# A change to a kernel

A Trainium2 kernel in Tile. Each change is traced through the code before it is run; then its result is given, and at the end why.

## The inputs

From the reference program:

~~~python
D_MODEL = 1024
BATCH = 1
SEQ = 256
DEPTH = 1
HEAD_DIM = 64
ROT_DIM = HEAD_DIM // 4
ROPE_THETA = 500000.0
QBLK = 128
DA_HEADS = 4
DA_V_DIM = 2 * HEAD_DIM
DA_QK_W = DA_HEADS * 2 * HEAD_DIM
DA_V_W = DA_HEADS * DA_V_DIM
DIL_PAIRS = ((128, 1), (512, 4), (2048, 16))
DIL_GROUPS = len(DIL_PAIRS)
DIL_HEADS = 8
DIL_W = DIL_HEADS * HEAD_DIM
IN_COLS = 2 * DA_QK_W + DA_V_W + 3 * DIL_GROUPS * DIL_W + 2 * D_MODEL
N_EXPERTS = 32
TOP_K = 4
D_FF = D_MODEL
SWIGLU_ALPHA = 1.702
SWIGLU_LIMIT = 7.0
MOE_BLK = 128
DN_ALPHA = (2 * DEPTH) ** 0.25
DN_BETA = (8 * DEPTH) ** -0.25
EPS = 1e-5
kernel_name = "hybrid_diffattn_dilated_moe_deepnorm"
_drawn_inputs = setup_inputs
def setup_inputs(seed: int = 0) -> dict:
    key = jax.random.key(seed)
    ks = jax.random.split(key, 24)
    f32 = jnp.float32
    L = DEPTH
    def nrm(k, shape, scale):
        return jax.random.normal(k, shape, f32) * scale
    return {
        "x": nrm(ks[0], (BATCH, SEQ, D_MODEL), 1.0),
        "w_in": nrm(ks[1], (L, D_MODEL, IN_COLS), D_MODEL ** -0.5),
        "b_gate": nrm(ks[2], (L, 2 * D_MODEL), 0.02),
        "lam_q1": nrm(ks[3], (L, HEAD_DIM), 0.1),
        "lam_k1": nrm(ks[4], (L, HEAD_DIM), 0.1),
        "lam_q2": nrm(ks[5], (L, HEAD_DIM), 0.1),
        "lam_k2": nrm(ks[6], (L, HEAD_DIM), 0.1),
        "subln_g": 1.0 + nrm(ks[7], (L, DA_V_DIM), 0.02),
        "w_oa": nrm(ks[8], (L, DA_V_W, D_MODEL), DA_V_W ** -0.5),
        "w_ob": nrm(ks[9], (L, DIL_W, D_MODEL), DIL_W ** -0.5),
        "w_o": nrm(ks[10], (L, D_MODEL, D_MODEL), DN_BETA * D_MODEL ** -0.5),
        "ln1_g": 1.0 + nrm(ks[11], (L, D_MODEL), 0.02),
        "ln1_b": nrm(ks[12], (L, D_MODEL), 0.02),
        "w_router": nrm(ks[13], (L, D_MODEL, N_EXPERTS), D_MODEL ** -0.5),
        "b_router": nrm(ks[14], (L, N_EXPERTS), 0.01),
        "w_gu": nrm(ks[15], (L, N_EXPERTS, D_MODEL, 2 * D_FF), D_MODEL ** -0.5),
        "b_gu": nrm(ks[16], (L, N_EXPERTS, 2 * D_FF), 0.02),
        "w_down": nrm(ks[17], (L, N_EXPERTS, D_FF, D_MODEL), DN_BETA * D_FF ** -0.5),
        "b_down": nrm(ks[18], (L, N_EXPERTS, D_MODEL), 0.02),
        "ln2_g": 1.0 + nrm(ks[19], (L, D_MODEL), 0.02),
        "ln2_b": nrm(ks[20], (L, D_MODEL), 0.02),
    }
def setup_inputs(seed=0):
    import zlib
    import numpy as np
    out = dict(_drawn_inputs(seed))
    spreads = {}
    factors = {'b_gate': 7.744,
     'lam_q1': 4.492,
     'lam_k1': 3.65,
     'lam_q2': 8.0,
     'subln_g': 5.358,
     'b_router': 4.492,
     'b_gu': 8.0,
     'b_down': 6.44,
     'ln2_g': 2.835,
     'ln2_b': 2.949}
    for name, (base, spread) in spreads.items():
        noise = np.random.default_rng([zlib.crc32(name.encode()), seed]).standard_normal(out[name].shape)
        drawn = base * np.exp(spread * noise) if base else spread * noise
        out[name] = __import__('jax').numpy.asarray(drawn.astype(out[name].dtype))
    for name, factor in factors.items():
        out[name] = (out[name] * factor).astype(out[name].dtype)
    return out
~~~

## The kernel

This version passes the check below. Parts that the changes do not touch are left out, as marked.

~~~python
from contextlib import ExitStack
import concourse.bass as bass
import concourse.tile as tile
from concourse import mybir
from concourse._compat import with_exitstack
F32 = mybir.dt.float32
F32R = mybir.dt.float32r
BF = mybir.dt.bfloat16
I32 = mybir.dt.int32
U32 = mybir.dt.uint32
AF = mybir.ActivationFunctionType
OP = mybir.AluOpType
AX = mybir.AxisListType
PSUM = bass.MemoryType.PSUM
T = 256
D = 1024
NE = 32
ALPHA = 2.0 ** 0.25
# ... lines 19 to 21 left out
TWO = {6: 2, 12: 3, 18: 4, 24: 5}
SCHED = [(0, 1), (1, 1)]
for _i in range(2, NE):
    SCHED.append((TWO[_i], 2) if _i in TWO else (_i + 4 - sum(p < _i for p in TWO), 1))
NST = 2
LATE = 20
AHEAD, PITCH = 3, 11
PARTS = (1, 4, 7, 8, 9, 11, 12)
FILLS = [(5, 6, 1), (7, 6, 1), (11, 7, 2), (12, 3, 2), (13, 2, 2), (13, 6, 1), (15, 3, 1), (18, 2, 2), (18, 5, 3), (18, 7, 2)]
DIL = [(9, 5, "s00"), (9, 7, "s01"), (10, 0, "n00"), (10, 1, "s10"), (10, 2, "n01"), (10, 3, "s11"), (10, 4, "t0"),
       (10, 5, "n10", "u0"), (10, 6, "s20"), (10, 7, "n11"), (11, 0, "t1"), (11, 1, "u1", "s21"), (11, 2, "n20"),
       (11, 3, "s30"), (11, 4, "n21"), (11, 5, "s31"), (11, 6, "n30"), (11, 7, "n31"), (12, 2, "o0"), (12, 3, "t2"),
# ... lines 34 to 42 stand in the diff
def layer(ctx: ExitStack, tc: tile.TileContext, x_tok, x_t, wmix, b_gate, lam, subln, ln, lnc, w_r, b_r, *rest):
    nc = tc.nc
    EW, (b_down, consts, first, masks, out) = rest[:12], rest[12:]
    def bcast(ap):
        return bass.AP(tensor=ap.tensor, offset=ap.offset, ap=[[0, 128]] + [list(a) for a in ap.ap])
    cp = ctx.enter_context(tc.tile_pool(name="cp", bufs=1, side="left"))
    ringa = ctx.enter_context(tc.tile_pool(name="ringa", bufs=6, side="left"))
    xp = ctx.enter_context(tc.tile_pool(name="xp", bufs=1, side="right"))
    gp = ctx.enter_context(tc.tile_pool(name="gp", bufs=1, side="right"))
    xt = ringa.tile([128, 8, T], F32, tag="slot", name="xt")
    chunk0 = [ringa.tile([128, 2064], F32, tag="slot", name="w") for _ in range(2)]
    for k0, k1 in ((0, 1), (1, 2), (2, 4), (4, 6), (6, 8)):
        nc.sync.dma_start(xt[:, k0:k1], x_t[:, k0:k1])
        nc.sync.dma_start(chunk0[k0 // 4][:, k0 % 4 * 512:(k0 % 4 + k1 - k0) * 512], wmix[0, :, k0 * 512:k1 * 512])
    x1 = xp.tile([128, 2, D], F32)
    def wchunk(i):
        if i == 0:
            return chunk0
        w = [ringa.tile([128, 2064], F32, tag="slot", name="w") for _ in range(2)]
# ... lines 62 to 65 left out
    cst = cp.tile([128, NCONST], F32)
    nc.sync.dma_start(cst, consts)
    ident = cst[:, C_ID:C_ID + 128]
    mhalf = cst[:, C_NH:C_NH + 1]
    lrow = cp.tile([32, 128], F32)
    nc.sync.dma_start(lrow, ln)
    tri = cp.tile([128, 128], BF)
    ones = cp.tile([128, 128], BF)
    man = ctx.enter_context(tc.manual_schedule())
    nc.vector.memset(ones, 1.0)
    mix = ExitStack()
    att = ExitStack()
    mp = mix.enter_context(tc.tile_pool(name="mp", bufs=1, side="right"))
    ws = mix.enter_context(tc.tile_pool(name="ws", bufs=4, side="right"))
# ... lines 80 to 82 left out
    sc = att2.enter_context(tc.tile_pool(name="sc", bufs=2, side="right"))
    ps1s = ExitStack()
    ps1 = ps1s.enter_context(tc.tile_pool(name="ps1", bufs=1, space=PSUM))
    cs1 = ap.tile([128, NFIRST], F32)
    nc.sync.dma_start(cs1, first)
    msk = ap.tile([128, 896], F32)
    nc.sync.dma_start(msk, masks)
    lamt = ap.tile([128, 4, 64], F32, name="lamt")
    slg = ap.tile([128, 128], F32, name="slg")
    nc.sync.dma_start(lamt.rearrange("p a d -> p (a d)"), bcast(lam))
    nc.sync.dma_start(slg, bcast(subln))
    def small(shape, name):
        return ws.tile(shape, F32, name=name, bufs=1)
    wr = small([128, 8, NE], "wr")
    brow = small([128, NE], "brow")
    csr = small([128, NE], "csr")
    wrg = small([128, 8, NE], "wrg")
# ... lines 100 to 106 stand in the diff
    def split(h, l, src):
# ... lines 108 to 115 stand in the diff
        f()
        for d in waiting:
            d[0] -= 1
        due = [d for d in waiting if d[0] <= 0]
        waiting[:] = [d for d in waiting if d[0] > 0]
        for d in due:
            d[1]()
    def later(delay, f):
        waiting.append([delay, f])
    def drain():
        while waiting:
# ... lines 127 to 131 left out
    parts, made = {}, [0]
    def fresh():
        h = ws.tile([128, 512], F32R, tag="wh", name="wh")
        l = ws.tile([128, 512], F32R, tag="wl", name="wl")
        return h, l
    def ahead(n):
        while made[0] < min(n, len(SEQ)):
# ... lines 139 to 142 left out
            if (i, c) == (19, 0):
                if k % 2 == 0:
                    w3.append(gp.tile([128, 2, 2, 512], F32R, tag=f"g{2 + k // 2}", name="w3"))
                hl = w3[-1][:, k % 2, 0], w3[-1][:, k % 2, 1]
            else:
                hl = fresh()
            if i < 16:
                src = wch[i][k // 4][:, k % 4 * 512:k % 4 * 512 + 512]
            else:
                src = wch[i][k // 2][:, k % 2 * 1024 + c * 512:k % 2 * 1024 + c * 512 + 512]
            split(*hl, src)
            parts[i, k, c] = hl
    w3 = []
    def tile_of(x, t):
        return x[..., t * 128:t * 128 + 128]
    def turn_of(x, t):
        return x[:, t:T:2]
    def classes(x):
# ... lines 161 to 169 stand in the diff
        if s_ == (1 if p else 5) and p + 2 < len(CH):
            wch[CH[p + 2]] = wchunk(CH[p + 2])
        ahead(8 * p + s_ + 1 + AHEAD)
        def f():
            for t in range(2):
                three(acc[t], ah, al, parts[i, k, c], ka, t, first, last, of)
        step(f)
        for hook in hooks.get((p, s_), ()):
            hook()
    hooks = {}
    def at(p, s_, f):
        hooks.setdefault((p, s_), []).append(f)
    def proj(i, of=turn_of):
        acc = [ps1.tile([128, 512], F32, tag="acc", name="acc", bufs=4) for _ in range(2)]
        for k in range(8):
            run(i, k, 0, acc, xh, xl, k, k == 0, k == 7, of)
        return acc
    def proj_qk(i):
        acc = proj(i)
        stage[0] += 1
        q = qs[:, stage[0] % 2]
        for t in range(2):
            nc.scalar.copy(q[:, t], acc[t])
        qv = q.rearrange("p t (h e) -> p t h e", e=64)
        qT = ap.tile([128, 4, T], F32, tag="qkT", name="qT", bufs=6)
        def flip(t):
            p = ps1.tile([128, 4, 128], F32, tag="tp", name="tp", bufs=2)
            for c in range(4):
                nc.tensor.transpose(p[:, c], q[:, t, c * 128:c * 128 + 128], ident)
            nc.vector.tensor_copy(qT[:, :, t * 128:t * 128 + 128], p)
        for t in range(2):
            ra = ap.tile([128, 8, 16], F32, tag="ra", name="ra", bufs=2)
            rb = ap.tile([128, 8, 16], F32, tag="rb", name="rb", bufs=2)
            cc = cs1[:, C_CC + 16 * t:C_CC + 16 * t + 16][:, None, :].to_broadcast([128, 8, 16])
            s0 = cs1[:, C_SS + 16 * t:C_SS + 16 * t + 8][:, None, :].to_broadcast([128, 8, 8])
            s1 = cs1[:, C_SS + 16 * t + 8:C_SS + 16 * t + 16][:, None, :].to_broadcast([128, 8, 8])
# ... lines 206 to 208 left out
            nc.gpsimd.tensor_tensor(qv[:, t, :, 0:16], ra, rb, op=OP.add)
            later(3 + 2 * t, lambda t=t: flip(t))
        return qT
    def proj_v(i):
        acc = proj(i)
        v = vs[:, i > 2]
        for t in range(2):
            nc.scalar.copy(v[:, t], acc[t])
        return v
    def proj_vc(i, g):
        acc = proj(i, tile_of)
        for t in range(2):
            for u in range(2):
                def out(t=t, u=u):
                    nc.scalar.copy(vc[g * 64:g * 64 + 64, 2 * t + u], acc[t][u * 64:u * 64 + 64])
# ... lines 224 to 233 left out
    def lambdas():
        scr = ap.tile([128, 64], F32, tag="ya", name="scr", bufs=2)
        for j in range(2):
            nc.vector.tensor_tensor_reduce(scr, lamt[:, 2 * j], lamt[:, 2 * j + 1], scale=1.0, scalar=0.0,
                                           op0=OP.mult, op1=OP.add, accum_out=lsum[:, j:j + 1])
        nc.scalar.activation(lsum[:, 0:2], lsum[:, 0:2], AF.Exp)
        nc.vector.tensor_scalar(lsum[:, 2:3], lsum[:, 0:1], lsum[:, 1:2], LAMBDA_INIT, op0=OP.subtract, op1=OP.add)
        nc.vector.tensor_scalar(neglam, lsum[:, 2:3], -1.0, None, op0=OP.mult)
        nc.vector.tensor_scalar(slg, slg, 1.0 - LAMBDA_INIT, None, op0=OP.mult)
        nc.vector.tensor_copy(tri, cs1[:, C_TRI:C_TRI + 128])
    def head(h):
        e = sc.tile([128, 2, 384], F32, tag="e", name="e", bufs=2)
        st = sc.tile([128, 16], F32, tag="st", name="st")
        of, MASK = (slice(0, 128), slice(128, 384)), (msk[:, 256:384], msk[:, 0:256])
        def scores(c):
            s = ps1.tile([128, 384], F32, tag="s", name="s", bufs=2)
            rs = slice(c * 64, c * 64 + 64)
            for t in range(2):
                nc.tensor.matmul(s[:, of[t]], tile_of(qa[rs, h], t), ka[rs, h, 0:128 + 128 * t], start=True, stop=True)
            for t in range(2):
                i = 2 * c + t
                nc.vector.tensor_tensor_reduce(e[:, c, of[t]], s[:, of[t]], MASK[t], scale=1.0, scalar=-3e38,
                                               op0=OP.add, op1=OP.max, accum_out=st[:, i:i + 1])
            nc.vector.tensor_scalar(st[:, 4 + 2 * c:6 + 2 * c], st[:, 2 * c:2 * c + 2], -0.125, None, op0=OP.mult)
            for t in range(2):
                i = 2 * c + t
                nc.scalar.activation(e[:, c, of[t]], e[:, c, of[t]], AF.Exp, bias=st[:, 4 + i:5 + i], scale=0.125,
                                     accum_out=st[:, 8 + i:9 + i])
        def difference():
            nc.vector.reciprocal(st[:, 12:16], st[:, 8:12])
            nc.vector.tensor_scalar(st[:, 14:16], st[:, 14:16], neglam, None, op0=OP.mult)
            for t in range(2):
                nc.vector.tensor_scalar(e[:, 1, of[t]], e[:, 1, of[t]], st[:, 14 + t:15 + t], None, op0=OP.mult)
                nc.vector.scalar_tensor_tensor(e[:, 0, of[t]], e[:, 0, of[t]], st[:, 12 + t:13 + t], e[:, 1, of[t]],
                                               op0=OP.mult, op1=OP.add)
# ... lines 269 to 272 left out
        def flip():
            p = ps1.tile([128, 3, 128], F32, tag="tp", name="tp", bufs=2)
            for k in range(3):
                nc.tensor.transpose(p[:, k], e[:, 0, k * 128:k * 128 + 128], ident)
            nc.scalar.copy(aT, p)
        def values():
            o.append(ps1.tile([128, 2, 128], F32, tag="s", name="o", bufs=2))
# ... lines 280 to 284 left out
        def norm():
            nc.vector.tensor_scalar(sq[:, 2:4], sq[:, 0:2], 1.0 / 128, EPS, op0=OP.mult, op1=OP.add)
            nc.gpsimd.tensor_tensor(sq[:, 4:6], sq[:, 2:4], mhalf.to_broadcast([128, 2]), op=OP.pow)
# ... lines 288 to 290 left out
        def back():
            p = ps1.tile([128, 2, 128], F32, tag="tp", name="tp", bufs=2)
            for t in range(2):
                nc.tensor.transpose(p[:, t], yn[:, t], ident)
# ... lines 295 to 306 left out
    def slot(i, n):
# ... lines 308 to 310 left out
        pool, tag = (rings[s_], "slot") if isinstance(s_, str) else s_
        return pool.tile([128, n], F32, tag=tag, name="w")
    def sources(j, idx):
        if j < NST:
# ... lines 315 to 318 left out
    def pool(name, bufs, side, st=ring):
        return st.enter_context(tc.tile_pool(name=name, bufs=bufs, side=side, reuse_waits="tile"))
# ... lines 321 to 323 left out
    def fill():
# ... lines 325 to 332 left out
        if c == 0:
            src[j] = sources(j, order[0:1, j:j + 1] if j >= NST else None)
# ... lines 335 to 344 left out
    for p, s_, n in FILLS:
        at(p, s_, lambda n=n: [fill() for _ in range(n)])
# ... lines 347 to 350 left out
    OFE = (slice(0, 256), slice(256, 640))
    def dilated_s(c, t):
# ... lines 353 to 355 left out
        e, st = dil[c]
        n = 128 + 128 * t
        ss = [ps1.tile([128, n + 128], F32, tag="s", name="s", bufs=2) for _ in range(2)]
        for j in range(2):
            rs = slice(j * 64, j * 64 + 64)
# ... lines 361 to 366 left out
        for j in range(2):
            i = 2 * t + j
            x = e[:, j, OFE[t]]
            nc.vector.tensor_tensor_reduce(x, ss[j], msk[:, 256 + OFE[t].start:256 + OFE[t].stop], scale=1.0, scalar=-3e38,
                                           op0=OP.add, op1=OP.max, accum_out=st[:, i:i + 1])
            nc.vector.tensor_scalar(st[:, 4 + i:5 + i], st[:, i:i + 1], -0.125, None, op0=OP.mult)
            nc.scalar.activation(x, x, AF.Exp, bias=st[:, 4 + i:5 + i], scale=0.125, accum_out=st[:, 8 + i:9 + i])
    def dilated_n(c, t):
        e, st = dil[c]
        nc.vector.reciprocal(st[:, 12 + 2 * t:14 + 2 * t], st[:, 8 + 2 * t:10 + 2 * t])
        for j in range(2):
            nc.vector.tensor_scalar(e[:, j, OFE[t]], e[:, j, OFE[t]], st[:, 12 + 2 * t + j:13 + 2 * t + j], None,
                                    op0=OP.mult)
    def flips(c, js, ks):
        p = ps1.tile([128, len(js), len(ks), 128], F32, tag="tp", name="tp", bufs=2)
        for i, j in enumerate(js):
            for u, k in enumerate(ks):
                nc.tensor.transpose(p[:, i, u], dil[c][0][:, j, k * 128:k * 128 + 128], ident)
        to = dil[c, "T"][:, js[0]:js[-1] + 1, ks[0]:ks[-1] + 1]
        if js == (1,):
            nc.vector.tensor_copy(to, p)
        else:
            nc.scalar.copy(to, p)
# ... lines 390 to 395 left out
    def dilated_o(c):
# ... lines 397 to 399 left out
        o = ps1.tile([128, 2, 128], F32, tag="s", name="o", bufs=2)
        cs = [slice(c * 128 + j * 64, c * 128 + j * 64 + 64) for j in range(2)]
        for q in range(4):
            for j in range(2):
                nc.tensor.matmul(o[j * 64:j * 64 + 64, :, 32 * q:32 * q + 32], vc[:, q, cs[j]],
                                 eT[:, j, 1:5:3, 32 * q:32 * q + 32], start=q == 0, stop=False, skip_group_check=True)
        for t, k, m in ((0, 0, 0), (1, 0, 2), (1, 1, 3)):
            for j in range(2):
                nc.tensor.matmul(o[j * 64:j * 64 + 64, t], vg[:, k, cs[j]], eT[:, j, m], start=False, stop=m == 3,
                                 skip_group_check=True)
        split(yb[0][:, 0, c], yb[0][:, 1, c], o.rearrange("p a b -> p (a b)"))
    dilated = {"s": dilated_s, "n": dilated_n, "t": dilated_t, "u": dilated_u, "o": dilated_o}
    lncol = cp.tile([128, 2, 8], F32, name="lncol")
    def inputs():
        nc.sync.dma_start(bc, bcast(b_gate[0:D]))
        nc.sync.dma_start(x1, x_tok)
        nc.sync.dma_start(wr, w_r)
        nc.sync.dma_start(lncol, lnc)
        nc.sync.dma_start(brow, bcast(b_r))
    def router_sums():
        nc.gpsimd.tensor_tensor(wrg, wr, lncol[:, 0][:, :, None].to_broadcast([128, 8, NE]), op=OP.mult)
        p = ps1.tile([2, NE], F32, tag="s", name="gb", bufs=2)
        for k in range(8):
            nc.tensor.matmul(p, lncol[:, :, k], wr[:, k], start=k == 0, stop=k == 7)
        gb = small([2, NE], "gb")
        nc.vector.tensor_copy(gb, p)
        def rows():
# ... lines 427 to 433 stand in the diff
    for h in range(4):
        later(1 + PITCH * h, lambda h=h: head(h))
    at(6, 2, inputs)
    at(8, 2, router_sums)
    for p, s_, *what in DIL:
        at(p, s_, lambda what=what: [dilated[w[0]](*[int(a) for a in w[1:]]) for w in what])
    for g in range(3):
        qg.append(proj_qk(3 + 3 * g))
        kg.append(proj_qk(4 + 3 * g))
    vg = proj_v(5)
    proj_vc(8, 0)
    def proj_gate(g, bc):
        acc = proj(12 + g)
        if not g:
            gates.extend(gp.tile([128, 4, 512], F32, tag=f"g{i + 2}", name=f"gates{i}") for i in range(2))
        for t in range(2):
            to = acc[t] if g == 1 else gates[t][:, g]
            nc.vector.tensor_tensor(to, acc[t], bc[:, (g % 2) * 512:(g % 2) * 512 + 512], op=OP.add)
            nc.scalar.activation(to, to, AF.Tanh, scale=0.5)
        if g == 1:
            for t in range(2):
                y = gates[t][:, 1]
                nc.vector.scalar_tensor_tensor(y, acc[t], 1.0, y, op0=OP.add, op1=OP.mult)
    def accs():
        a = [[ps1.tile([128, 512], F32, tag="acc", name="acc", bufs=4) for _ in range(2)] for _ in range(2)]
        return [[a[c][t] for c in range(2)] for t in range(2)]
    mh = mp.tile([128, 8, T], F32R, tag="ah", name="mh")
    ml = mp.tile([128, 8, T], F32R, tag="al", name="ml")
    def gated(b, c, acc):
        for t in range(2):
            g = gates[t][:, 2 * b + c]
            nc.vector.scalar_tensor_tensor(g, g, 1.0, acc[t][c], op0=OP.add, op1=OP.mult)
        def flip(t):
            p = ps1.tile([128, 4, 128], F32, tag="tp", name="tp", bufs=2)
            for k in range(4):
                nc.tensor.transpose(p[:, k], gates[t][:, 2 + c, k * 128:k * 128 + 128], ident)
            h = mh[:, 4 * c:4 * c + 4, t * 128:t * 128 + 128]
            nc.scalar.activation(h, p, AF.Copy, scale=0.5)
            nc.vector.scalar_tensor_tensor(ml[:, 4 * c:4 * c + 4, t * 128:t * 128 + 128], p, 0.5,
                                           h.bitcast(F32), op0=OP.mult, op1=OP.subtract)
        if b:
            for t in range(2):
                g = gates[t][:, 2 + c]
                nc.vector.tensor_tensor(g, g, gates[t][:, c], op=OP.add)
                later(2 + t, lambda t=t: flip(t))
    def gated_product(b, yy):
        acc = accs()
        for c in range(2):
            for k in range(4):
                run(16 + b, k, c, [acc[t][c] for t in range(2)], yy[:, 0], yy[:, 1], k, k == 0, k == 3)
            if (b, c) != (0, 1):
                gated(b, c, acc)
            else:
                nc.scalar.copy(gates[0][:, 1], acc[0][1])
                nc.vector.tensor_copy(gates[1][:, 1], acc[1][1])
    proj_vc(11, 1)
    proj_gate(0, bc)
    att2.close()
    rings["c"] = pool("ringc", 2, "left")
    wk0 = pool("wk0", 1, "left")
    bc2 = wk0.tile([128, D], F32, tag="xg0", name="bgate")
    nc.sync.dma_start(bc2, bcast(b_gate[D:]))
    gated_product(0, ya)
    proj_gate(1, bc)
    proj_gate(2, bc2)
# ... lines 499 to 640 stand in the diff
    wk = pool("wk", 1, "right", ex)
    def spread(which, i):
        p = ps1.tile([128, 512], F32, tag="tp", name="lnp", bufs=2)
        for q in range(4):
            r = 16 * which + 4 * i + q
            nc.tensor.matmul(p[:, q * 128:q * 128 + 128], ident[0:32, r:r + 1].to_broadcast([32, 128]), lrow,
                             start=True, stop=True)
        return p
    def norm_spread():
        w = chunks["norm"]
        for i in range(4):
            later(3 + 3 * i, lambda i=i: nc.scalar.copy(w[:, i * 512:i * 512 + 512], spread(1, i)))
    def onehot(rank, oh):
        for t in range(2):
            nc.vector.tensor_scalar(oh[:, t], cst[:, C_IO:C_IO + 64], rank[t], None, op0=OP.is_equal)
    def weighted(rank, gate):
        og = wk.tile([128, 2, 128], F32, tag="og", name="og")
        for t in range(2):
            nc.vector.tensor_scalar(og[:, t], cst[:, C_IO:C_IO + 128], rank[t], gate[t], op0=OP.is_equal, op1=OP.mult)
        ogT = wk.tile([128, 2, 128], F32, tag="ogT", name="ogT", bufs=2)
        def flip():
            p = ps1.tile([128, 2, 128], F32, tag="tp", name="ogp", bufs=2)
            for t in range(2):
                nc.tensor.transpose(p[:, t], og[:, t], ident)
            nc.scalar.copy(ogT, p)
        later(2, flip)
        return ogT
    xgs = [(wk0, "xg0"), (wk, "xg")]
    def gather(oh, n):
        xgs.append(xgs.pop(0))
        xg = xgs[-1][0].tile([128, 8, 128], F32, tag=xgs[-1][1], name="xg")
        def half(k):
            p = ps1.tile([128, 4, 128], F32, tag="tp", name="xgp", bufs=2)
            for i in range(4):
                for t in range(2):
                    nc.tensor.matmul(p[:, i, 0:n], x1[:, t, (k + i) * 128:(k + i) * 128 + 128], oh[:, t, 0:n],
# ... lines 677 to 681 left out
    def bias_of(w):
        bias = cp.tile([128, 16], F32, tag="bgu", name="bgu", bufs=3)
        nc.gpsimd.tensor_copy(bias, w[:, 2048:2064])
        return bias
    def expert_in(ws_, xg, b, n, done, between=None):
        g = ps1.tile([128, 512], F32, tag="s", name="gu", bufs=2)
        def pair(k):
            for u in range(2):
                o = k % 2 * 1024 + u * 512
                nc.tensor.matmul(g[u * 64:u * 64 + 64, :], xg[:, k, b * 64:b * 64 + 64], ws_(4 * n + k // 2)[:, o:o + 512],
                                 start=k == 0, stop=k == 7)
        for k in range(8):
# ... lines 694 to 701 stand in the diff
        gt = wk.tile([128, 512], F32, tag="gt", name="gt", bufs=2)
        nc.scalar.copy(gt, g)
        def flip():
            p = ps1.tile([128, 4, 2, 64], F32, tag="tp", name="gup", bufs=2)
            for c in range(4):
                nc.tensor.transpose(p[:, c].rearrange("p u s -> p (u s)"), gt[:, c * 128:c * 128 + 128], ident)
            h = wk.tile([128, 4, 2, 64], F32, tag="h", name="h")
            a = act[:, 4 * n:4 * n + 4]
            nc.vector.tensor_tensor(h, p, bias[:, :, :, None].to_broadcast([128, 4, 2, 64]), op=OP.add)
            nc.vector.tensor_scalar(h[:, :, 0], h[:, :, 0], 7.0, None, op0=OP.min)
            nc.scalar.activation(a, h[:, :, 0], AF.Sigmoid, scale=1.702)
            nc.vector.tensor_scalar(h[:, :, 1], h[:, :, 1], 7.0, -7.0, op0=OP.min, op1=OP.max)
            nc.vector.tensor_tensor(a, a, h[:, :, 0], op=OP.mult)
            nc.vector.scalar_tensor_tensor(a, h[:, :, 1], 1.0, a, op0=OP.add, op1=OP.mult)
# ... lines 716 to 719 left out
    def back(d, ogT, n, cs, ended=None, delay=2):
        dn = wk.tile([128, 512], F32, tag="gt", name="ds_", bufs=2)
        nc.scalar.copy(dn[:, cs], d[:, cs])
        def add():
            for t in range(2):
                add_to_y(ogT[:, t], dn[:, cs], t, n, cs)
                if ended:
                    ended(t, n, cs)
        later(delay, add)
    def expert_out(ws_, act, ogT, done, late, last=False):
# ... lines 730 to 736 left out
        def quarter(c, k, cs):
            for u in range(2):
                o = (k + u) * 256
                nc.tensor.matmul(d[1][u * 64:u * 64 + 64, cs], act[:, k + u], ws_(c)[:, o:o + 256],
                                 start=k == 0, stop=k == 6, skip_group_check=True)
        for c in ORDER[late][8:]:
            n, h = divmod(c - 8, 2)
            if h == 0 or last and n:
                d[n] = ps1.tile([128, 512], F32, tag="s", name="dn", bufs=2)
            if last and n:
                cs = slice(h * 256, h * 256 + 256)
                for k in range(0, 8, 2):
                    step(lambda: quarter(c, k, cs))
                back(d[n], ogT, n, cs, last_norm, 4 - 2 * h)
# ... lines 751 to 755 left out
            if h:
                back(d[n], ogT, n, slice(0, 512), last_norm if last else None)
    y = [[ps1.tile([128, 512], F32, tag="acc", name="y", bufs=4) for _ in range(2)] for _ in range(2)]
    touched = set()
    def add_to_y(lhs, rhs, t, n, cs=slice(0, 512)):
        nc.tensor.matmul(y[t][n][:, cs], lhs, rhs, start=(t, n) not in touched, stop=False, skip_group_check=True)
        touched.add((t, n))
    def cols(a, k, j):
        return [a[:, k + t, j:j + 1] for t in range(2)]
    def rank(j, b):
        if b == 0:
            return cols(rgs, 0, j)
        r = cp.tile([128, 2], F32, tag="rk", name="rk", bufs=4)
        nc.vector.tensor_scalar(r, rgs[:, 0:2, j], 64.0 * b, None, op0=OP.subtract)
        return [r[:, t:t + 1] for t in range(2)]
    key = cp.tile([128, NE], F32)
    col = cp.tile([NE, 4], F32)
    cmp = cp.tile([NE, NE], F32)
    perm = cp.tile([NE, NE], F32)
    oc = cp.tile([128, 2, NE], F32)
    order = cp.tile([128, NE], I32)
    gw = cp.tile([128, 2, 4], F32)
    gs = cp.tile([128, 8], F32)
    rgT = cp.tile([NE, 4, 128], F32)
    rgs = cp.tile([128, 4, NE], F32)
    cap = cst[:, C_CAP:C_CAP + NE]
    cums = cp.tile([128, 2, 1 + NE], F32)
    cum = cums[:, 1]
    nov = cp.tile([128, 1], I32)
    cnt = cp.tile([128, 1], F32)
    def sort_a():
        p = ps1.tile([128, 2, NE], F32, tag="tp", name="cn", bufs=2)
        nc.tensor.matmul(p[:, 0], ones, mkb[:, 0], start=True, stop=False)
        nc.tensor.matmul(p[:, 0], ones, mkb[:, 1], start=False, stop=True)
        nc.tensor.matmul(p[0:NE, 1, 0:1], mkb[:, 0], ones[:, 0:1], start=True, stop=False)
        nc.tensor.matmul(p[0:NE, 1, 0:1], mkb[:, 1], ones[:, 0:1], start=False, stop=True)
        nc.vector.scalar_tensor_tensor(key, p[:, 0], 32.0, cst[:, C_KEY:C_KEY + NE], op0=OP.mult, op1=OP.add)
        nc.vector.tensor_copy(col[:, 3:4], p[0:NE, 1, 0:1])
        nc.vector.tensor_scalar(col[:, 0:1], col[:, 3:4], 32.0, cst[0:NE, C_KEYC:C_KEYC + 1], op0=OP.mult, op1=OP.add)
        nc.vector.tensor_scalar(cmp, key[0:NE], col[:, 0:1], None, op0=OP.is_gt)
        nc.vector.tensor_reduce(col[:, 1:2], cmp, axis=AX.X, op=OP.add)
        nc.vector.tensor_scalar(perm, cst[0:NE, C_POS:C_POS + NE], col[:, 1:2], None, op0=OP.is_equal)
    def sort_b():
        p = ps1.tile([128, 2, NE], F32, tag="tp", name="po", bufs=2)
        nc.tensor.matmul(p[:, 0], cst[0:NE, C_ECOL:C_ECOL + 1].to_broadcast([NE, 128]), perm, start=True, stop=True)
        nc.tensor.matmul(p[:, 1], col[:, 3:4].to_broadcast([NE, 128]), perm, start=True, stop=True)
        nc.vector.tensor_copy(oc, p)
        nc.vector.tensor_copy(order, oc[:, 0])
    def gates_of_four():
        nc.vector.tensor_scalar(gs[:, 0:2], top[:, :, 0], -1.0, None, op0=OP.mult)
        for t in range(2):
            nc.scalar.activation(gw[:, t], top[:, t, 0:4], AF.Exp, bias=gs[:, t:t + 1], accum_out=gs[:, 2 + t:3 + t])
        nc.vector.reciprocal(gs[:, 4:6], gs[:, 2:4])
        for t in range(2):
            nc.vector.tensor_scalar(gw[:, t], gw[:, t], gs[:, 4 + t:5 + t], None, op0=OP.mult)
            nc.vector.tensor_tensor(eq[:, t], eq[:, t], gw[:, t][:, :, None].to_broadcast([128, 4, NE]), op=OP.mult)
            nc.vector.tensor_reduce(rg[:, 2 + t], eq[:, t].rearrange("p j e -> p e j"), axis=AX.X, op=OP.add)
    def sort_c():
        p = ps1.tile([NE, 4, 128], F32, tag="tp", name="prt", bufs=2)
        for j in range(4):
            nc.tensor.transpose(p[:, j], rg[:, j], ident)
        nc.vector.tensor_copy(rgT, p)
    def sort_d():
        p = ps1.tile([128, 4, NE], F32, tag="tp", name="prs", bufs=2)
# ... lines 820 to 822 left out
    def scale_rows():
        def part(c, i):
            p = spread(0, 2 * i + c)
            for t in range(2):
                z = x1[:, t, c * 512:c * 512 + 512]
                nc.vector.tensor_tensor(z, z, p, op=(OP.mult, OP.add)[i])
# ... lines 829 to 831 left out
    def overflow():
# ... lines 833 to 835 left out
        for m in range(1, 4):
            nc.gpsimd.tensor_scalar(ov[:, 2], ov[:, 0], 64.0 * m, None, op0=OP.is_gt)
            nc.gpsimd.tensor_tensor(ov[:, 1], ov[:, 1], ov[:, 2], op=OP.add)
        nc.gpsimd.memset(cums, 0.0)
        nc.gpsimd.tensor_copy(cums[:, 0, 1:], ov[:, 1])
        for m in range(5):
# ... lines 842 to 844 left out
            nc.gpsimd.tensor_tensor(b[:, 1 + s:], a[:, 1 + s:], a[:, 1:1 + NE - s], op=OP.add)
        nc.gpsimd.tensor_copy(nov, cum[:, NE:NE + 1])
        nc.gpsimd.memset(cnt, 0.0)
    for _ in range(3):
# ... lines 849 to 856 left out
    blocks = [(j, b) for j, (_, nb) in enumerate(SCHED) for b in range(nb)]
    place = {(j, 0): (xg0, j) for j in range(NST)}
    def prepare(j):
        for b in range(SCHED[j][1]):
            if (j, b) not in place:
                i = blocks.index((j, b))
                two = blocks[i:i + 2]
                oh = wk0.tile([128, 2, 128], F32, tag="oh", name="oh")
# ... lines 865 to 869 left out
    def residual():
        aid = wk0.tile([128, 128], F32, tag="oh", name="aid")
        nc.vector.tensor_scalar(aid, ident, ALPHA, None, op0=OP.mult)
        for t in range(2):
            for n in range(2):
                later(2 + 2 * t + n, lambda t=t, n=n: (add_to_y(rgT[:, 2 + t], bdn[:, n * 512:n * 512 + 512], t, n),
                                           add_to_y(aid, x1[:, t, n * 512:n * 512 + 512], t, n)))
    stt = [cp.tile([128, 3, 6], F32, tag="bns2", name="bns2", bufs=2) for _ in range(2)]
    mv = [cp.tile([128, 5], F32, tag="mv", name="mv", bufs=2) for _ in range(2)]
    def last_norm(t, n, cs):
        i = n + cs.start // 256
        nc.vector.bn_stats(stt[t][:, i], y[t][n][:, cs])
        if i == 2:
            norm_end(stt[t], mv[t])
            if t == 0:
                nc.gpsimd.tensor_scalar(mv[0][:, 4:5], mv[0][:, 0:1], mv[0][:, 3:4], -1.0, op0=OP.mult, op1=OP.mult)
    for j, (_, nb) in enumerate(SCHED):
# ... lines 887 to 889 left out
        acts = [wk.tile([128, 8, 64], F32, tag="act", name="act", bufs=2) for _ in range(nb)]
        ogTs = []
        bias = bias_of(chunks[j, 0])
        if j == NE - 3:
            norm_spread()
        for n in range(2):
            for b in range(nb):
                done = fill if b == nb - 1 else None
                g = expert_in(of_j, *place[j, b], n, done, second_rows if j + n == 0 else None)
                expert_in_end(bias, g, n, acts[b], 0 if j == NE - 1 else 1 if late else 2)
# ... lines 900 to 913 left out
    with tc.If(n_over > 0):
        with tc.For_i(0, n_over, 1):
            sel = wk.tile([128, 3, NE], F32, tag="og", name="sel")
            val = cp.tile([128, 8], F32, tag="val", name="val")
            ei = cp.tile([128, 1], I32, tag="ei", name="ei")
# ... lines 919 to 922 left out
            nc.vector.tensor_tensor(sel[:, 1], sel[:, 1], cap, op=OP.add)
            for i, row in enumerate([oc[:, 0], sel[:, 1], rgs[:, 0], rgs[:, 1], rgs[:, 2], rgs[:, 3]]):
                nc.vector.tensor_tensor_reduce(sel[:, 2], sel[:, 0], row, scale=1.0, scalar=0.0, op0=OP.mult,
                                               op1=OP.add, accum_out=val[:, i:i + 1])
# ... lines 927 to 935 left out
            oh = wk0.tile([128, 2, 128], F32, tag="oh", name="oh")
# ... lines 937 to 942 left out
            bias = bias_of(w12[0])
            for n in range(2):
                expert_in_end(bias, expert_in(w12.__getitem__, xg, 0, n, None), n, act, 1)
            expert_out(w12.__getitem__, act, ogT, None, False)
            drain()
            nc.vector.tensor_scalar(cnt, cnt, 1.0, None, op0=OP.add)
        for t in range(2):
            for n, c0, c1 in ((0, 0, 512), (1, 0, 256), (1, 256, 512)):
                last_norm(t, n, slice(c0, c1))
    def out_piece(t, c0, c1):
        nc.sync.dma_start(out[t, :, c0:c1], x1[:, t, c0:c1])
    h, g, b = x1[:, 0, 0:512], lnt[:, 0:512], lnt[:, D:D + 512]
    nc.scalar.activation(h, y[0][0], AF.Identity, bias=mv[0][:, 4:5], scale=mv[0][:, 3:4])
    nc.gpsimd.tensor_tensor(h, h, g, op=OP.mult)
    nc.gpsimd.tensor_tensor(h, h, b, op=OP.add)
    for t, c in ((0, 1), (1, 0), (1, 1)):
        h = x1[:, t, c * 512:c * 512 + 512]
        nc.vector.scalar_tensor_tensor(h, y[t][c], mv[t][:, 0:1], lnt[:, c * 512:c * 512 + 512], op0=OP.subtract,
                                       op1=OP.mult)
        for u in range(1 + t * c):
            n = 512 >> t * c
            c0 = c * 512 + u * n
            h = x1[:, t, c0:c0 + n]
            nc.vector.scalar_tensor_tensor(h, h, mv[t][:, 3:4], lnt[:, D + c0:D + c0 + n], op0=OP.mult, op1=OP.add)
            out_piece(t, c0, c0 + n)
# ... lines 968 to 972 left out
def _layout(inputs):
# ... lines 974 to 981 left out
    w_o = inputs["w_o"][0]
    a["wmix"] = np.concatenate([w_in, half(inputs["w_oa"][0]), half(inputs["w_ob"][0]), half(w_o[:512]),
                                half(w_o[512:])])
# ... lines 985 to 993 left out
    bias = inputs["b_gu"][0].reshape(NE, 2, 8, 128).transpose(0, 3, 2, 1).reshape(NE, 128, 16)
    a["wg0"] = np.concatenate([gu[:, 0], bias], axis=2)
# ... lines 996 to 1001 left out
    c = np.zeros((128, NCONST), np.float32)
# ... lines 1003 to 1005 left out
    c[:, C_IO:C_IO + 128] = p % 64 + 1
    f[:, C_TRI:C_TRI + 128] = p[:, None] < p[None, :]
    c[:, C_IOE:C_IOE + NE] = p[:NE]
    freq = np.float32(500000.0) ** (-np.arange(0, 16, 2, dtype=np.float32) / np.float32(16))
    ang = order.astype(np.float32)[:, None] * freq.astype(np.float32)[None, :]
    cos, sin = np.cos(ang).reshape(2, 128, 8), np.sin(ang).reshape(2, 128, 8)
    for t in range(2):
        f[:, C_CC + 16 * t:C_CC + 16 * t + 16] = np.concatenate([cos[t], cos[t]], axis=1)
        f[:, C_SS + 16 * t:C_SS + 16 * t + 16] = np.concatenate([-sin[t], sin[t]], axis=1)
    e = np.arange(NE)
    key = (31 - e) + np.where(e < NST, 65536.0 * (NST - e), 0.0)
    c[:, C_KEY:C_KEY + NE] = key
    c[:NE, C_KEYC] = key
# ... lines 1019 to 1026 stand in the diff
    q = order.reshape(2, 128, 1)
    k = order.reshape(1, T)
    of_class = np.stack([order.reshape(2, 4, 32)[:, c].T.reshape(64) for c in np.arange(128) // 32])
    m[:, 0:256][k <= q[1]] = 0.0
    for t, n, c in ((0, 128, 256), (1, 256, 512)):
        m[:, c:c + n][(k <= q[t])[:, :n] & (q[t] - k <= 128)[:, :n]] = 0.0
        for g, dilation in ((0, 4), (1, 16)):
            m[:, c + n + 64 * g:c + n + 64 * g + 64][(of_class <= q[t]) & ((q[t] - of_class) % dilation == 0)] = 0.0
    a["masks"] = m
    return a, order
_ARGS = ["x_tok", "x_t", "wmix", "b_gate", "lam", "subln", "ln", "lnc", "w_r", "b_r"] + [
    f"wg{c}" for c in range(8)] + [f"wd{c}" for c in range(4)] + ["b_down", "consts", "first", "masks"]
def kernel(**inputs):
# ... lines 1040 to 1045 left out
    for name in _ARGS:
        a = np.ascontiguousarray(laid[name])
        arrays[f"in_{name}_dram"] = a
        args.append(nc.dram_tensor(f"in_{name}_dram", a.shape, mybir.dt.from_np(a.dtype), kind="ExternalInput").ap())
# ... lines 1050 to 1057 left out
~~~

## The check

Each version is built for the chip and then run in the instruction-level simulator with its race detector on. The run must end, and the outputs must be finite and agree with the reference within bounds. A version can fail by a data race, a semaphore race, a deadlock, NaN or inf, wrong values, a read of memory that it has not written, or a refusal by the build. The simulator fills memory that was never written with NaN and refuses most reads of bytes that still belong to an earlier tile. Tile gives a tile its slot at its first write; tiles of one tag take their slots in the order in which the code first writes them, while other ready work may be reordered; a deadlock over slots is found when the kernel is built. The race detector takes semaphore waits and drains, with what follows from them, as order. Queue order serves between TensorE's matmuls and transposes, except in the row-tile case below; on another engine it does not order a compute instruction's write after an earlier compute instruction's read, whatever the distance. It also counts as data races, when nothing orders them, two engines on one PSUM bank and 32-partition quadrant, reads included; two matmuls from different row tiles of one tiling mode into one bank and quadrant; and two Pool instructions in which different Q7 cores both read or both write the same 16 partitions, the cores being counted from each operand's start partition. A wait on an engine's compute instruction covers its earlier compute instructions. Most reads of SBUF or PSUM bytes last written under another tensor's name are refused, padding included.

## Change 1, to the kernel above

~~~diff
--- before.py
+++ after.py
@@ -34,9 +34,9 @@
        (12, 4, "u2", "o1"), (12, 5, "t3"), (12, 6, "u3", "o2"), (12, 7, "o3")]
 ORDER = [list(range(8)) + [8, 10, 9, 11], list(range(12))]
 C_ID, C_IO = 0, 128
-C_KEY, C_POS, C_CAP, C_IOE, C_FOLD = 256, 288, 320, 352, 384
-C_KEYC, C_ECOL, C_NH, C_ONE = 416, 417, 418, 419
-NCONST = 420
+C_KEY, C_POS, C_CAP, C_IOE = 256, 288, 320, 352
+C_KEYC, C_ECOL, C_NH = 384, 385, 386
+NCONST = 387
 C_TRI, C_CC, C_SS = 0, 128, 160
 NFIRST = 192
 @with_exitstack
@@ -100,7 +100,6 @@
     lg = small([128, 2, NE], "lg")
     lgs = small([128, 2, NE], "lgs")
     eq = small([128, 2, 4, NE], "eq")
-    lts = small([128, 128], "lts")
     bc = mp.tile([128, D], F32, tag="bc", name="bgate")
     xh = mp.tile([128, 8, T], F32R, tag="ah", name="xh")
     xl = mp.tile([128, 8, T], F32R, tag="al", name="xl")
@@ -108,8 +107,8 @@
         nc.scalar.copy(h, src)
         nc.vector.tensor_tensor(l, src, h.bitcast(F32), op=OP.subtract)
     warm = ps1.tile([128, 128], F32, tag="s", name="warm", bufs=2)
-    for i in range(40):
-        nc.tensor.matmul(warm, ones, ones, start=i == 0, stop=i == 39)
+    for i in range(31):
+        nc.tensor.matmul(warm, ones, ones, start=i == 0, stop=i == 30)
     lsum = cp.tile([128, 4], F32)
     waiting = []
     def step(f):
@@ -161,9 +160,13 @@
         return x.rearrange("p (t c i) -> p c i t", t=2, c=4)
     def three(o, ah, al, hl, k, t, first, last, of=tile_of):
         h, l = of(ah[:, k], t), of(al[:, k], t)
-        nc.tensor.matmul(o, h, hl[0], start=first, stop=False)
-        nc.tensor.matmul(o, h, hl[1], start=False, stop=False)
-        nc.tensor.matmul(o, l, hl[0], start=False, stop=last)
+        n = 0
+        for o in o if isinstance(o, tuple) else (o,):
+            cs = slice(n, n + o.shape[1])
+            n = cs.stop
+            nc.tensor.matmul(o, h, hl[0][:, cs], start=first, stop=False)
+            nc.tensor.matmul(o, h, hl[1][:, cs], start=False, stop=False)
+            nc.tensor.matmul(o, l, hl[0][:, cs], start=False, stop=last)
     def run(i, k, c, acc, ah, al, ka, first, last, of=tile_of):
         p = CH.index(i)
         s_ = SEQ.index((i, k, c)) % 8
@@ -427,7 +430,7 @@
             p = ps1.tile([128, 2, NE], F32, tag="s", name="bw", bufs=2)
             for i in range(2):
                 nc.tensor.matmul(p[:, i], ident[0:2, i:i + 1].to_broadcast([2, 128]), gb, start=True, stop=True)
-            nc.vector.tensor_copy(csr, p[:, 0])
+            nc.vector.tensor_scalar(csr, p[:, 0], -1.0, None, op0=OP.mult)
             nc.vector.tensor_tensor(brow, brow, p[:, 1], op=OP.add)
         later(2, rows)
     qg, kg, dil = [], [], {}
@@ -499,142 +502,138 @@
     proj_gate(3, bc2)
     gated_product(1, yb[0])
     acc = accs()
+    acc[1][1] = acc[1][1][:, 0:256], ps1.tile([128, 256], F32, tag="s", name="acc", bufs=2)
     for c in range(2):
         for k in range(4):
             run(18, k, c, [acc[t][c] for t in range(2)], mh, ml, k, k == 0, False)
     top = cp.tile([128, 2, 8], F32)
     tix = cp.tile([128, 2, 8], U32)
-    tixf = cp.tile([128, 2, 4], F32)
     mkb = cp.tile([128, 2, NE], BF)
     io32 = cst[:, C_IOE:C_IOE + NE]
     rg = cp.tile([128, 4, NE], F32)
     zT0 = mp.tile([128, 2, 4, 128], F32, tag="bc", name="zT0")
     oh0 = wk0.tile([128, 2, 64 * NST], F32, tag="oh", name="oh0")
-    xg0 = wk0.tile([128, 8, 64 * NST], F32, tag="xg0", name="xg0")
-    mvs = [(cp.tile([128, 2, 6], F32, tag="bns", name="bns", bufs=2),
-            cp.tile([128, 5], F32, tag="mv", name="mv", bufs=2)) for _ in range(2)]
-    def normed(t, c, st=True):
-        zs = x1[:, t, c * 512:c * 512 + 512]
-        nc.vector.scalar_tensor_tensor(zs, zs, ALPHA, acc[t][c], op0=OP.mult, op1=OP.add)
+    mvs = [(cp.tile([128, 2 + t, 6], F32, name=f"bns{t}"),
+            cp.tile([128, 5], F32, tag="mv", name="mv", bufs=2)) for t in range(2)]
+    def normed(t, c0, c1, o, st=True):
+        zs = x1[:, t, c0:c1]
+        nc.vector.scalar_tensor_tensor(zs, zs, ALPHA, o, op0=OP.mult, op1=OP.add)
         if st:
-            stats(t, c)
-    def stats(t, c):
-        nc.vector.bn_stats(mvs[t][0][:, c], x1[:, t, c * 512:c * 512 + 512])
+            stats(t, c0, c1)
+    def stats(t, c0, c1):
+        nc.vector.bn_stats(mvs[t][0][:, (c0 + 256) // 512 if c0 < 768 else 2], x1[:, t, c0:c1])
     def norm_end(stt, mv):
         nc.vector.bn_aggr(mv[:, 0:2], stt)
         nc.vector.tensor_scalar(mv[:, 2:3], mv[:, 1:2], EPS, None, op0=OP.add)
         nc.gpsimd.tensor_tensor(mv[:, 3:4], mv[:, 2:3], mhalf, op=OP.pow)
-    def norm_shift(t, mv):
+    def norm_shift(mv):
         nc.vector.scalar_tensor_tensor(mv[:, 4:5], mv[:, 0:1], -1.0, mv[:, 3:4], op0=OP.mult, op1=OP.mult)
-        nc.vector.scalar_tensor_tensor(lgs[:, t], csr, mv[:, 4:5], brow, op0=OP.mult, op1=OP.add)
     def norm_rows(t):
         mv = mvs[t][1]
         for c in range(2):
             z = x1[:, t, c * 512:c * 512 + 512]
             nc.scalar.activation(z, z, AF.Identity, bias=mv[:, 4:5], scale=mv[:, 3:4])
-    def flip_rows(t, c):
-        p = ps1.tile([128, 4, 128], F32, tag="tp", name="tp", bufs=2)
-        for k in range(4):
-            nc.tensor.transpose(p[:, k], x1[:, t, (4 * c + k) * 128:(4 * c + k) * 128 + 128], ident)
-        zT = ws.tile([128, 4, 128], F32, tag="wh", name="zT") if t else zT0[:, c]
+    def flip_rows(t, k0, n, zT):
+        p = ps1.tile([128, n, 128], F32, tag="tp", name="tp", bufs=2)
+        for k in range(n):
+            nc.tensor.transpose(p[:, k], x1[:, t, (k0 + k) * 128:(k0 + k) * 128 + 128], ident)
         nc.scalar.copy(zT, p)
         return zT
-    def logits(lt, zT, c):
-        for k in range(4):
-            nc.tensor.matmul(lt[32 * k:32 * k + 32, :], wrg[:, 4 * c + k], zT[:, k], start=c == 0, stop=c == 1)
-    def logits_copy(lt):
-        nc.scalar.copy(lts, lt)
-        return lts
-    def logits_end(lts):
-        lp = ps1.tile([128, NE], F32, tag="tp", name="lp", bufs=2)
-        nc.tensor.matmul(lp, lts, cst[:, C_FOLD:C_FOLD + NE], start=True, stop=True)
-        return lp
-    def top4(t, lp):
-        nc.vector.scalar_tensor_tensor(lg[:, t], lp, mvs[t][1][:, 3:4], lgs[:, t], op0=OP.mult, op1=OP.add)
+    lp = ps1.tile([128, 4, NE], F32, tag="s", name="lp", bufs=2)
+    def into(i, l, r, start=False):
+        nc.tensor.matmul(lp[:, i], l, r, start=start, stop=True, skip_group_check=True)
+    def logits(t, k0, n, zT):
+        for k in range(n):
+            into(t, zT[:, k], wrg[:, k0 + k], t + k0 + k == 0)
+    def top4(t):
+        mv = mvs[t][1]
+        nc.vector.scalar_tensor_tensor(lg[:, t], csr, mv[:, 0:1], lp[:, t], op0=OP.mult, op1=OP.add)
+        nc.vector.scalar_tensor_tensor(lg[:, t], lg[:, t], mv[:, 3:4], brow, op0=OP.mult, op1=OP.add)
         nc.vector.max(top[:, t], lg[:, t])
         nc.vector.max_index(tix[:, t], top[:, t], lg[:, t])
-        nc.vector.tensor_copy(tixf[:, t], tix[:, t, 0:4])
         nc.vector.tensor_tensor(eq[:, t], io32[:, None, :].to_broadcast([128, 4, NE]),
-                                tixf[:, t][:, :, None].to_broadcast([128, 4, NE]), op=OP.is_equal)
+                                tix[:, t, 0:4][:, :, None].to_broadcast([128, 4, NE]), op=OP.is_equal)
         with nc.allow_low_precision("zeros and ones"):
             nc.vector.tensor_reduce(mkb[:, t], eq[:, t].rearrange("p j e -> p e j"), axis=AX.X, op=OP.add)
     def ranks(t):
         if t:
-            nc.tensor.matmul(pr[:, 1], ones, mkb[:, 0], start=True, stop=False)
-        nc.tensor.matmul(pr[:, t], tri, mkb[:, t], start=not t, stop=True)
+            into(3, ones, mkb[:, 0])
+        into(2 + t, tri, mkb[:, t])
     def places(t):
-        nc.vector.scalar_tensor_tensor(rg[:, t], pr[:, t], 1.0, mkb[:, t], op0=OP.add, op1=OP.mult)
-        for j in range(NST):
-            nc.vector.tensor_scalar(oh0[:, t, j * 64:j * 64 + 64], cst[:, C_IO:C_IO + 64], rg[:, t, j:j + 1], None,
-                                    op0=OP.is_equal)
+        nc.vector.scalar_tensor_tensor(rg[:, t], lp[:, 2 + t], 1.0, mkb[:, t], op0=OP.add, op1=OP.mult)
+        nc.vector.tensor_tensor(oh0[:, t].rearrange("p (j i) -> p j i", j=NST),
+                                cst[:, C_IO:C_IO + 64][:, None, :].to_broadcast([128, NST, 64]),
+                                rg[:, t, 0:NST][:, :, None].to_broadcast([128, NST, 64]), op=OP.is_equal)
     def first_rows(t, ks):
         for k in ks:
-            nc.tensor.matmul(xg0p[k // 2][:, k % 2], x1[:, t, k * 128:k * 128 + 128], oh0[:, t],
-                             start=t == 0 and k % 2 == 0, stop=t == 1, skip_group_check=True)
-    def first_out(i):
-        for u in range(2):
-            k = 2 * i + u
-            g, b = lncol[:, 0, k:k + 1], lncol[:, 1, k:k + 1]
-            if i % 2:
-                nc.scalar.activation(xg0[:, k], xg0p[i][:, u], AF.Identity, bias=b, scale=g)
-            else:
-                nc.vector.tensor_scalar(xg0[:, k], xg0p[i][:, u], g, b, op0=OP.mult, op1=OP.add)
+            nc.tensor.matmul(xg0p[k % 4][:, k // 4], x1[:, t, k * 128:k * 128 + 128], oh0[:, t],
+                             start=t == 0 and k < 4, stop=t == 1, skip_group_check=True)
+    def first_out(k):
+        g, b = lncol[:, 0, k:k + 1], lncol[:, 1, k:k + 1]
+        if k % 2:
+            nc.scalar.activation(xg0[:, k], xg0p[k % 4][:, k // 4], AF.Identity, bias=b, scale=g)
+        else:
+            nc.vector.tensor_scalar(xg0[:, k], xg0p[k % 4][:, k // 4], g, b, op0=OP.mult, op1=OP.add)
     assert not waiting
     ahead(len(SEQ))
     while filled[0] < NS - 3:
         fill()
-    lt = [ps1.tile([128, 128], F32, tag="s", name="lt", bufs=2) for _ in range(2)]
-    def w_o(t, c, ks):
+    def w_o(t, c, ks, h=None):
         for k in ks:
-            three(acc[t][c], mh, ml, parts[19, k, c], 4 + k, t, False, k == 3)
+            hl = parts[19, k, c]
+            o = acc[t][c]
+            if h is not None:
+                o, hl = o[h], [x[:, h * 256:h * 256 + 256] for x in hl]
+            three(o, mh, ml, hl, 4 + k, t, False, k == 3)
+    zT1 = wk0.tile([128, 8, 128], F32, tag="xg0", name="zT1")
     w_o(0, 0, range(4))
-    normed(0, 0)
+    normed(0, 0, 512, acc[0][0])
     w_o(0, 1, range(4))
-    z00 = flip_rows(0, 0)
-    normed(0, 1)
+    flip_rows(0, 0, 4, zT0[:, 0])
+    normed(0, 512, 1024, acc[0][1])
     norm_end(*mvs[0])
-    norm_shift(0, mvs[0][1])
+    norm_shift(mvs[0][1])
     w_o(1, 0, range(2))
-    z01 = flip_rows(0, 1)
+    flip_rows(0, 4, 4, zT0[:, 1])
     w_o(1, 0, range(2, 3))
-    logits(lt[0], z00, 0)
+    logits(0, 0, 4, zT0[:, 0])
     w_o(1, 0, range(3, 4))
-    logits(lt[0], z01, 1)
-    lts0 = logits_copy(lt[0])
-    normed(1, 0, False)
+    logits(0, 4, 4, zT0[:, 1])
+    normed(1, 0, 512, acc[1][0], False)
     norm_rows(0)
-    w_o(1, 1, range(1))
-    lp0 = logits_end(lts0)
-    top4(0, lp0)
-    w_o(1, 1, range(1, 2))
-    z10 = flip_rows(1, 0)
-    w_o(1, 1, range(2, 4))
-    pr = ps1.tile([128, 2, NE], F32, tag="s", name="pr", bufs=2)
-    stats(1, 0)
-    logits(lt[1], z10, 0)
+    top4(0)
+    w_o(1, 1, range(2), 0)
+    flip_rows(1, 0, 4, zT1[:, 0:4])
+    w_o(1, 1, range(2, 4), 0)
+    stats(1, 0, 512)
+    logits(1, 0, 4, zT1[:, 0:4])
+    normed(1, 512, 768, acc[1][1][0])
     ranks(0)
-    normed(1, 1)
+    w_o(1, 1, range(3), 1)
+    flip_rows(1, 4, 2, zT1[:, 4:6])
+    places(0)
+    w_o(1, 1, range(3, 4), 1)
+    logits(1, 4, 2, zT1[:, 4:6])
+    normed(1, 768, 1024, acc[1][1][1])
     norm_end(*mvs[1])
-    z11 = flip_rows(1, 1)
-    logits(lt[1], z11, 1)
-    lts1 = logits_copy(lt[1])
-    places(0)
     xg0p = [ps1.tile([128, 2, 128], F32, tag="acc", name="xgp0", bufs=4) for _ in range(4)]
-    first_rows(0, range(2))
-    norm_shift(1, mvs[1][1])
+    first_rows(0, range(1))
+    flip_rows(1, 6, 2, zT1[:, 6:8])
+    first_rows(0, range(1, 3))
+    logits(1, 6, 2, zT1[:, 6:8])
+    first_rows(0, range(3, 8))
+    norm_shift(mvs[1][1])
     norm_rows(1)
-    lp1 = logits_end(lts1)
-    first_rows(0, range(2, 8))
-    top4(1, lp1)
+    top4(1)
     ranks(1)
     places(1)
-    for i in range(2):
-        first_rows(1, [2 * i, 2 * i + 1])
-        first_out(i)
-    def second_rows():
-        for i in range(2, 4):
-            first_rows(1, [2 * i, 2 * i + 1])
-            first_out(i)
+    xg0 = wk0.tile([128, 8, 64 * NST], F32, tag="xg0", name="xg0")
+    for k in range(3):
+        first_rows(1, [k])
+        first_out(k)
+    def second_rows(k):
+        first_rows(1, [k + 3])
+        first_out(k + 3)
     mix.close()
     ex = ExitStack()
     rings["d"] = pool("ringd", 3, "right", ex)
@@ -694,8 +693,8 @@
             step(lambda: pair(k))
             if done and k % 2:
                 done()
-            if between and k == 3:
-                between()
+            if between and k < 5:
+                between(k)
         return g
     def expert_in_end(bias, g, n, act, delay):
         bias = bias[:, 8 * n:8 * n + 8].rearrange("p (c u) -> p c u", u=2)
@@ -1019,8 +1018,6 @@
     c[:NE, C_ECOL] = e
     c[:, C_POS:C_POS + NE] = [r for r, _ in SCHED]
     c[:, C_NH] = -0.5
-    c[:, C_ONE] = 1.0
-    c[:, C_FOLD:C_FOLD + NE] = p[:, None] % NE == p[None, :NE]
     c[:, C_CAP:C_CAP + NE] = [64 * n for _, n in SCHED]
     a["consts"], a["first"] = c, f
     m = np.full((128, 896), NEG, np.float32)
~~~

### Trace

1. Hunks in order.
 - Constants: C_FOLD and C_ONE go, C_KEYC/C_ECOL/C_NH move to 384/385/386, NCONST becomes 387.
 - `lts` (ws pool) goes.
 - Warm matmuls go from 40 to 31.
 - `three` accepts a tuple of outputs and slices `hl`.
 - `csr` is stored negated.
 - `acc[1][1]` becomes half of an "acc" bank plus a new [128,256] tile of tag "s".
 - `tixf` goes, and bns tiles become `bns0` and `bns1`.
 - `flip_rows`, `logits`, `top4`, `ranks`, `places`, `first_rows`, `first_out` and `w_o` are rewritten, `logits`, `top4`, `ranks` and `places` around one PSUM tile `lp` (tag "s").
 - `zT1` and then `xg0` use wk0 tag "xg0".
 - `between(k)` runs for k < 5 instead of once at k == 3.
 - The host fills of C_ONE and C_FOLD go.

2. Constants. `NCONST = 387` covers columns 0 to 386: POS at 288, CAP at 320, IOE at 352 to 383, then 384, 385, 386. Host array and `cst` share NCONST. No printed line after the change names C_ONE, C_FOLD, `lts` or `tixf`. `lgs` is still created but never written, so it takes no slot.

3. `three`. For a plain output `cs` is 0:512 and the three matmuls are as before. For the tuple, the first trip gives `cs` 0:256 and the second 256:512, each written into its own bank with `start=first`. In `run(18, k, 1, ...)` at t = 1, k = 0, both banks get a start; k = 1 to 3 accumulate. `w_o(1, 1, ks, h)` passes `o[h]` and `x[:, h * 256:h * 256 + 256]`, so `cs` is 0:256 of the right half. Call h = 0 runs k 0,1 then 2,3; h = 1 runs 0,1,2 then 3. Every product is added once. `stop` falls at k = 3 in each.

4. Does the "s" tag, two slots, run out? Order of first writes: the acc half in `run(18, 0, 1)`, then `lp` in `logits(0, 0, 4, ...)`. The last DIL entry is at p = 12, and `assert not waiting` precedes the section. The next "s" tile is expert 0's `g`: it takes the acc half's slot, whose last read is `normed(1, 768, 1024, acc[1][1][1])`, emitted earlier. The second `g` takes `lp`'s slot after `places(1)`, also earlier. No cycle forms.

5. "acc" tag. The four `xg0p` tiles reuse acc[0][0], acc[1][0], acc[0][1], acc[1][1], all read by `normed` before the first `first_rows`. `xg0p[3]` is first written in `first_rows(0, range(3, 8))`, after `normed(1, 512, 768, ...)`. The y tiles come next. Could y be written before `second_rows(4)` reads `xg0p[3][:, 1]`? The scheduling lines around `residual` are left out; its operands need `rgT` from the sort, and the experts' adds follow a completed block. Nothing printed puts one inside the first five steps.

6. Accumulation bits in `lp`. `into(t, zT[:, k], wrg[:, k0 + k], t + k0 + k == 0)` gives a start only at t = 0, k0 = 0, k = 0. The Trainium skill (PSUM page) says a first_mm matmul clears the bits of the whole bank on the quadrants written, and that a matmul without it overwrites where the bit is clear and adds where set. All outputs are 128 partitions. Column block 0: eight matmuls, first starts, seven add. Block 1: k0 = 0 first write overwrites, then seven add (4, 2, 2). Block 2: `ranks(0)` overwrites. Block 3: `ones·mkb0` overwrites, `tri·mkb1` adds. No later start clears a live block.

7. `xg0p` bits. `start=t == 0 and k < 4`: k = 0 to 3 start their banks; k = 4 to 7 at t = 0 overwrite columns 128 to 255, whose bits are clear; t = 1 adds everywhere. k = 3 precedes k = 7. Sums are complete before each `first_out(k)`, which follows `first_rows(1, [k])`.

8. Bank sharing between engines. VectorE reads `lp[:, 0]` in `top4(0)` while TensorE later writes `lp[:, 1]`; `first_out(0)` reads `xg0p[0]` before k = 4 at t = 1 writes that bank. Each pair is inside one tensor, and Tile orders same-bank accesses of two engines in a tensor. The two halves of acc[1][1] are in separate banks, so the h = 0 read does not meet the h = 1 writes. No row tiles are involved: `lp` matmuls all have K = 128.

9. Router arithmetic. csr = −Σ(g·w). First op: csr·mean + lp; second: ·rstd + brow. That equals rstd·(z·gw − mean·Σgw) + brow, the old value with `lgs` folded in. Each op has one PSUM input at most. `norm_end` writes mv[:, 0:4] before.
 `logits` needs raw z: `flip_rows(0, ...)` precedes `norm_rows(0)`, and `flip_rows(1, 6, 2, ...)` precedes `norm_rows(1)`. `first_rows(0, ...)` follows `norm_rows(0)` and `places(0)`.

10. Statistics index. `(c0 + 256) // 512`: c0 = 0 gives 0, 512 gives 1; 768 takes 2. For t = 0 the tile has rows 0 and 1, both written; for t = 1 rows 0, 1, 2 from `stats(1, 0, 512)`, 512–768 and 768–1024. Are unequal chunks aggregated properly? `last_norm` uses the same widths 512, 256, 256 through `norm_end`, with count-carrying six-value records, so the weighting is already exercised.

11. Mixed dtypes: `tix[:, t, 0:4]` (U32) against `io32` (F32) under is_equal. The Trainium skill (VectorE page) says compute is fp32 and integer operands are converted, exact below 2^24; indices are below 32. `max_index` writes `tix` first. `mkb` in bf16 beside fp32 already shows differing input dtypes. A builder restriction on U32 is the remaining doubt.

12. `places`: out [128, 2, 64], iota broadcast over j, `rg[:, t, 0:2]` broadcast over i; same values as the two old compares.

13. wk0 tag "xg0": bc2, zT1 [128,8,128], xg0 [128,8,128], each 4 KiB. zT1 is first written after `proj_gate(3, bc2)`; xg0 first in `first_out(0)`, after `logits(1, 6, 2, ...)`. Every zT1 column read is written: 0:4, 4:6, 6:8.

14. `second_rows(k)`: expert 0 runs pair(0), then between(0) makes xg0[:, 3]; pair(3) comes three steps later. between(4) makes column 7, and pair(7) follows. Columns 0 to 2 exist before pair(0).

15. Weighing: no race, cycle, missing write or arithmetic fault was found. The riskiest new access is the accumulation of four column blocks in `lp`, closed by `t + k0 + k == 0` being the only start. Residual doubts are the U32 operand and the unprinted scheduling around y. A pass is expected.

Verdict before the run: it passes the check (chance of passing: 80 in 100).

### Result

The version passed the check.

## Why change 1 passed

A near version deadlocked:

~~~text
DeadlockException: Deadlock detected!
Tile zT_2805 (needed by I-2891, InstTensorCopy from kernel.py::541) is waiting for a slot of tag 'wh' of pool 'ws' (bufs=4); all of that tag's slots are held by wh_2787, wh_2791, wh_2795, wh_2799.
If the tiles on a line above must be live at the same time, raise bufs= for their tag or give some of them another tag.
  line 1048, in kernel: with tile.TileContext(nc) as tc:
~~~

From that version to this one:

~~~diff
--- before.py
+++ after.py
@@ -514,5 +514,4 @@
     zT0 = mp.tile([128, 2, 4, 128], F32, tag="bc", name="zT0")
     oh0 = wk0.tile([128, 2, 64 * NST], F32, tag="oh", name="oh0")
-    xg0 = wk0.tile([128, 8, 64 * NST], F32, tag="xg0", name="xg0")
     mvs = [(cp.tile([128, 2 + t, 6], F32, name=f"bns{t}"),
             cp.tile([128, 5], F32, tag="mv", name="mv", bufs=2)) for t in range(2)]
@@ -587,5 +586,5 @@
                 o, hl = o[h], [x[:, h * 256:h * 256 + 256] for x in hl]
             three(o, mh, ml, hl, 4 + k, t, False, k == 3)
-    zT1 = [ws.tile([128, 4, 128], F32, tag="wh", name="zT") for _ in range(2)]
+    zT1 = wk0.tile([128, 8, 128], F32, tag="xg0", name="zT1")
     w_o(0, 0, range(4))
     normed(0, 0, 512, acc[0][0])
@@ -605,22 +604,22 @@
     top4(0)
     w_o(1, 1, range(2), 0)
-    flip_rows(1, 0, 4, zT1[0])
+    flip_rows(1, 0, 4, zT1[:, 0:4])
     w_o(1, 1, range(2, 4), 0)
     stats(1, 0, 512)
-    logits(1, 0, 4, zT1[0])
+    logits(1, 0, 4, zT1[:, 0:4])
     normed(1, 512, 768, acc[1][1][0])
     ranks(0)
     w_o(1, 1, range(3), 1)
-    flip_rows(1, 4, 2, zT1[1][:, 0:2])
+    flip_rows(1, 4, 2, zT1[:, 4:6])
     places(0)
     w_o(1, 1, range(3, 4), 1)
-    logits(1, 4, 2, zT1[1][:, 0:2])
+    logits(1, 4, 2, zT1[:, 4:6])
     normed(1, 768, 1024, acc[1][1][1])
     norm_end(*mvs[1])
     xg0p = [ps1.tile([128, 2, 128], F32, tag="acc", name="xgp0", bufs=4) for _ in range(4)]
     first_rows(0, range(1))
-    flip_rows(1, 6, 2, zT1[1][:, 2:4])
+    flip_rows(1, 6, 2, zT1[:, 6:8])
     first_rows(0, range(1, 3))
-    logits(1, 6, 2, zT1[1][:, 2:4])
+    logits(1, 6, 2, zT1[:, 6:8])
     first_rows(0, range(3, 8))
     norm_shift(mvs[1][1])
@@ -629,4 +628,5 @@
     ranks(1)
     places(1)
+    xg0 = wk0.tile([128, 8, 64 * NST], F32, tag="xg0", name="xg0")
     for k in range(3):
         first_rows(1, [k])
~~~

The near version breaks at tag `wh` of pool `ws`, `bufs=4`. In `ahead`, only `(i, c) == (19, 0)` goes to `w3`; the four `parts[19, k, 1]` come from `fresh()`, and the late `w_o(1, 1, ..., 1)` calls still read all four, so they are the four `wh` tiles the message names as holding every slot.

The change splits their use. `w_o(1, 1, range(2), 0)` and `w_o(1, 1, range(2, 4), 0)` read only columns 0:256; `w_o(1, 1, range(3), 1)` and `w_o(1, 1, range(3, 4), 1)` read the rest later. `flip_rows(1, 0, 4, ...)` lies between them. With `zT1` in `wh`, its copy, `nc.scalar.copy(zT, p)` (line 541 of that version, counted from the diff's line numbers), waits for a slot that only those later matmuls free. `logits(1, 0, 4, ...)`, which needs that copy, is written before them. Nothing but the written order, under `tc.manual_schedule()`, puts those matmuls after `logits(1, 0, 4, ...)`; with that order kept, this is the cycle the build refused.

The kernel before the change also put `zT` in `wh`, but `w_o(1, 1, range(1))` and `w_o(1, 1, range(1, 2))` had already finished with tiles 0 and 1 before `z10 = flip_rows(1, 0)`.

Here `zT1 = wk0.tile([128, 8, 128], F32, tag="xg0", name="zT1")` takes the one `xg0` slot of `wk0`: `bc2` ends at `proj_gate(3, bc2)`, and `xg0` is first written in `first_out(0)`, after `logits(1, 6, 2, zT1[:, 6:8])`. The deciding rule, a slot being taken at first write, is stated with the check; the message shows the shortage.

The trace in hindsight. Step 13 decided it: it placed `bc2`, `zT1` and `xg0` one after another in the single `xg0` slot, with each first write after the earlier tile's last read. The trace did not examine tag `wh`, where the near version broke, and so did not say why `zT1` had to leave it; step 15 named the `lp` accumulation as riskiest instead. The pass settles the U32 operand doubt of step 11 for this build and simulator, and the y-tile order doubt of step 5, which rested on left-out lines. A chip run was not run.

To carry over. When a change splits the reads of ring tiles into an early and a late pass, recount which of the tag's slots are still held at each first write placed between the passes.
